# A change to a kernel

A Trainium2 kernel in raw Bass. Each change is traced through the code before it is run; then its result is given, and at the end why.

## The inputs

From the reference program:

~~~python
D_MODEL = 1024
BATCH = 1
SEQ = 512
DEPTH = 1
D_PLE = 256
HEAD_DIM = 64
ROPE_DIM = HEAD_DIM // 4
ROPE_THETA = 500000.0
N_HEADS_A = 8
N_HEADS_B = 8
WIDTH_A = N_HEADS_A * HEAD_DIM
WIDTH_B = N_HEADS_B * HEAD_DIM
N_IDX_HEADS = 8
IDX_DIM = 64
TOPK_MAX = 256
Q_BLOCK = 128
EPS = 1e-6
NEG = -1e30
SPLITS = (WIDTH_A, HEAD_DIM, HEAD_DIM, WIDTH_A,
          N_IDX_HEADS * IDX_DIM, IDX_DIM, N_IDX_HEADS,
          WIDTH_B, WIDTH_B, WIDTH_B, N_HEADS_B, WIDTH_B)
D_IN = sum(SPLITS)
ROPE_THETA_2 = 10000.0
BLOCK = 128
SWA_HEADS = 8
SWA_KV_HEADS = 2
SWA_GROUP = SWA_HEADS // SWA_KV_HEADS
WINDOW = 128
MLA_HEADS = 8
MLA_NOPE_DIM = 64
MLA_ROPE_DIM = 32
MLA_V_DIM = 64
MLA_QK_DIM = MLA_NOPE_DIM + MLA_ROPE_DIM
Q_LORA_RANK = 384
KV_LORA_RANK = 256
D_FF = -(-8 * D_MODEL // (3 * 256)) * 256
IN_WIDTH = int(sum(IN_SIZES))
IN_OFFSETS = [int(v) for v in np.cumsum(IN_SIZES)[:-1]]
_drawn_inputs = setup_inputs
def setup_inputs(seed=0):
    out = dict(first_inputs(seed))
    for name, value in second_inputs(seed + 1).items():
        if name != "x":
            out[name + "_2"] = value
    return out
def setup_inputs(seed=0):
    import zlib
    import numpy as np
    out = dict(_drawn_inputs(seed))
    spreads = {}
    factors = {'g_post': 4.427,
     'g_ple': 4.707,
     'mix_norm_g_2': 8.0,
     'swa_sinks_2': 182.463,
     'q_norm_g_2': 8.0,
     'kv_norm_g_2': 8.0,
     'ffn_norm_g_2': 5.708,
     'final_norm_g_2': 23.931}
    for name, (base, spread) in spreads.items():
        noise = np.random.default_rng([zlib.crc32(name.encode()), seed]).standard_normal(out[name].shape)
        drawn = base * np.exp(spread * noise) if base else spread * noise
        out[name] = __import__('jax').numpy.asarray(drawn.astype(out[name].dtype))
    for name, factor in factors.items():
        out[name] = (out[name] * factor).astype(out[name].dtype)
    return out
~~~

## The kernel

This version passes the check below. Parts that the changes do not touch are left out, as marked.

~~~python
from contextlib import ExitStack
import numpy as np
import concourse.bass as bass
from concourse import mybir
F32 = mybir.dt.float32
F32R = mybir.dt.float32r
BF16 = mybir.dt.bfloat16
ALU = mybir.AluOpType
ACT = mybir.ActivationFunctionType
P = 128
S = 512
NB = S // P
D = 1024
KD = D // P
DH = 64
# ... lines 16 to 24 left out
DFF = 2816
CH = 2048
# ... lines 27 to 62 left out
    for n, half, freqs in (
        ("1", 8, f(500000.0) ** (-np.arange(8, dtype=f) / f(8))),
        ("2", 32, f(10000.0) ** (-np.arange(0, 64, 2, dtype=f) / f(64))),
        ("3", 16, f(10000.0) ** (-np.arange(0, 32, 2, dtype=f) / f(32))),
    ):
# ... lines 68 to 71 left out
def halves_apart():
    head, half, f = np.meshgrid(np.arange(H), np.arange(2), np.arange(DH // 2), indexing="ij")
    at = S // 2 * (head // 4) + P * half + DH // 2 * (head % 4) + f
# ... lines 75 to 82 left out
def plan_weights():
    chunks, units = [], {}
    def unit(name, rows, per, pieces, heads=1):
        first, n = len(chunks), heads * sum(w for _, _, w in pieces)
        sizes = per if isinstance(per, list) else [per] * (rows // P // per)
        k = 0
        for size in sizes:
            off, ps = 0, []
            for arr, col, w in pieces:
                ps.append((arr, k * P, col, w, off, heads))
                off += w
            assert size * n <= CH
            chunks.append((size, n, ps, k))
            k += size
        units[name] = (first, len(sizes), rows // P, n)
# ... lines 98 to 126 left out
    for i in range(2, 4):
        unit(f"n{i}", D, 4, [(w2, O2_GA + 512 * i, 512)])
    for i in range(2):
        for n, arr in (("za", "w_o_swa_2"), ("zb", "w_o_mla_2")):
            unit(f"{n}{i}", WA, 4, [(arr, 512 * i, 512)])
    for i in range(2):
# ... lines 133 to 139 stand in the diff
          UNITS["kvl"][0], UNITS["kvl"][0] + 1, UNITS["ukv"][0]]
LAST_OF = {f + n - 1: name for name, (f, n, _, _) in UNITS.items()}
# ... lines 142 to 157 left out
def side_steps(unit, groups):
    first, n, _, _ = UNITS[unit]
# ... lines 160 to 163 left out
SIDE_FIRST = {"fox": 8, "dsa": 8, "swa": 10, "mla": 8}
# ... lines 165 to 168 left out
def side_count(name, i):
    first = SIDE_FIRST[name]
    done = first + min(SIDE_ALL - first, max(0, i - SIDE_FROM + 1))
    return done + sum(per * max(0, i - start + 1) for start, per in SIDE_TAIL[name])
def side_end(name, tile):
    step = 12 + 4 * (tile % 2) + 16 * (tile // 2)
    return next(i for i in range(NU + 9) if side_count(name, i) >= step)
PAIR_HI_AT, PAIR_LO_AT = {6: 2, 14: 3}, {6: 2, 14: 3}
# ... lines 177 to 182 stand in the diff
    use = {}
    def fill(stage, banks):
        use[stage] = []
        for b in banks:
            use[stage].append((b, count[b]))
            count[b] += 1
# ... lines 189 to 214 left out
    fill("norm2", [6, 7]); fill("pg0", four); fill("pg1", four)
    fill("norm3", [6, 7])
    fill("sq", four); fill("norm4", [6, 7]); fill("skv", four)
    fill("ql", four); fill("kvl", four)
    fill("t.sk", [4, 5, 6, 7])
    fill("t.cq", [4, 5, 6]); fill("t.ck", [7, 3])
    attention("swa")
    fill("t.kr", [6]); fill("uqn", four); fill("uqr", [4, 5, 6, 7])
    fill("ukn", four); fill("t.mq", [0, 1]); fill("ukv", [4, 5, 6, 7])
    attention("mla")
# ... lines 225 to 233 stand in the diff
    ctx = ExitStack()
    with ctx:
        def sb(name, shape, dt=F32):
            return ctx.enter_context(nc.sbuf_tensor(name, shape, dt))
        def sem(name):
            return ctx.enter_context(nc.semaphore(name))
        def place(name, offset, shape, dt=F32):
            with ExitStack() as st:
                if offset:
                    st.enter_context(nc.sbuf_tensor("below_" + name, [P, int(offset * 256)], F32))
                return st.enter_context(nc.sbuf_tensor(name, shape, dt))
        rT = sb("rT", [P, NB])
        ident = sb("ident", [P, P])
# ... lines 247 to 258 left out
        qs = sb("qs", [P, 2, H])
        lf_parts = sb("lf_parts", [P, 2, NB * H], F32R)
        sb("pad", [P, 40])
        w_raw = sb("w_raw", [P, 2, CH])
        w_hi = sb("w_hi", [P, 2, CH], F32R)
        w_lo = sb("w_lo", [P, 2, CH], F32R)
        aH = sb("aH", [P, KD, S], F32R)
        aL = sb("aL", [P, KD, S], F32R)
        rB = sb("rB", [P, S])
        ssum = sb("ssum", [P, S])
        sq = sb("sq", [P, 2, S])
        cst = place("cst", 106.5, [P, CST_W - P])
        cum_table = place("cum_table", 127, [P, S], F32R)
        xT = place("xT", 0, [P, KD, S])
# ... lines 273 to 333 left out
        gates2 = ([sgN0[:, j, :] for j in range(NB)] + [sgN1[:, j, :] for j in range(NB)]
                  + [sq[:, 0, :], sq[:, 1, :], ssum[:], sgN2[:]] + [sgN3[:, j, :] for j in range(NB)])
        uH2, uL2 = place("uH2", 40, [P, KD, S], F32R), place("uL2", 56, [P, KD, S], F32R)
# ... lines 337 to 347 stand in the diff
            return cst[:, o - P:o - P + w]
        def rope_tab(name, half):
# ... lines 350 to 354 left out
        w_hi_ready, w_lo_ready, w_used = sem("w_hi_ready"), sem("w_lo_ready"), sem("w_used")
# ... lines 356 to 380 left out
        p_hi_ready, p_lo_ready = sem("p_hi_ready"), sem("p_lo_ready")
        x_new, y_ready = sem("x_new"), sem("y_ready")
# ... lines 383 to 389 stand in the diff
        dve_step, act_step = sem("dve_step"), sem("act_step")
        first_half_hi = sem("first_half_hi")
        last_gate, last_y, last_square = sem("last_gate"), sem("last_y"), sem("last_square")
        rows_moved = sem("rows_moved")
# ... lines 394 to 399 stand in the diff
            return (qbT, kbT)[part][:, j, :].bitcast(F32R)
        def att_done(name):
            b, n = USE[name + ".o"][H - 1]
            return emptied[b], n + 1
        def wait_filled(eng, stage, i):
            b, n = USE[stage][i]
            eng.wait_ge(filled[b], n + 1)
        def wait_emptied(eng, stage, i):
            b, n = USE[stage][i]
            eng.wait_ge(emptied[b], n + 1)
        def bank_of(stage, i):
            return bank[USE[stage][i][0]]
        def empties(ins, stage, i):
            ins.then_inc(emptied[USE[stage][i][0]], 1)
        def wait_used(eng, c):
            if c in LAST_OF:
                wait_filled(eng, LAST_OF[c], len(USE[LAST_OF[c]]) - 1)
            else:
                eng.wait_ge(w_used, sum(1 for i in range(c + 1) if i not in LAST_OF))
# ... lines 419 to 425 left out
        def p_views(a, i, pt, part):
            h, b = a.units[i]
            at = [p_place(a, h, kb, b) for kb in p_order(a, h, b)]
# ... lines 429 to 438 left out
        def qi_ready(eng, part_, k):
            steps_ready, chunks_ready = ((qi_hi, w_hi_ready), (qi_lo, w_lo_ready))[part_]
            if k % 4 == 3:
                eng.wait_ge(chunks_ready, k // 4 + 1)
            else:
                eng.wait_ge(steps_ready, 3 * (k // 4) + k % 4 + 1)
        def qi_done(ins, part_, k):
            steps_ready, chunks_ready = ((qi_hi, w_hi_ready), (qi_lo, w_lo_ready))[part_]
            ins.then_inc(chunks_ready if k % 4 == 3 else steps_ready, 1)
        def summed(n, j):
            return 8 * (n - 1) + j - (1 if n > 3 or j == 8 and n == 3 else 0)
# ... lines 450 to 455 stand in the diff
            landed.append(total[c % 2])
        block = ctx.enter_context(nc.Block())
        @block.sync
        def _(sp_):
            sp_.dma_start(gv[:], dram["gains"]).then_inc(gains_landed, 16)
            xv = dram["xT"].rearrange("(k p) t -> p k t", p=P)
            def load(c):
                if c >= 2:
                    sp_.wait_ge(w_hi_ready, c - 1)
                    sp_.wait_ge(w_lo_ready, c - 1)
                per, n, ps, _ = CHUNKS[c]
                v = w_view(w_raw, c)
                for arr, r0, c0, w, off, heads in ps:
# ... lines 469 to 475 left out
                    sp_.dma_start(v[:, :, off:off + w], src).then_inc(w_landed[c % 2], 16)
            def load_cum(h):
                sp_.dma_start(cB[:, h % 2, :], cum_dram[h:h + 1, :].broadcast_to([P, S])).then_inc(cum_landed[h % 2], 16)
            def stack_head(h):
                sp_.wait_ge(pair_hi_ready, 2 * (h // 2) + 2)
                sp_.wait_ge(pair_lo_ready, 2 * (h // 2) + 2)
                r = slice(DH * (h % 2), DH * (h % 2) + DH)
                hi, lo = ([f(p, h // 2)[r, :] for p in range(2)] for f in (pair_hi, pair_lo))
# ... lines 484 to 487 left out
            arr, _, c0, w, _, _ = CHUNKS[0][2][0]
# ... lines 489 to 497 left out
            for c in range(2, len(CHUNKS)):
# ... lines 499 to 502 left out
                if c == UNITS["vb"][0]:
                    wait_emptied(sp_, "cum", 0)
                    sp_.dma_start(cum_dram, cT[:, :]).then_inc(cum_stored, 16)
                    sp_.wait_ge(cum_stored, 16)
# ... lines 507 to 511 left out
                if c == UNITS["qa"][0]:
                    for h in range(2, H):
                        wait_emptied(sp_, "fox.l", NB * (h - 1) - 1)
                        load_cum(h)
                        stack_head(h)
                if c == UNITS["wo0"][0] + 1:
                    sp_.wait_ge(u_lo_ready, 16)
                    sp_.dma_start(xT[:], xv).then_inc(x_back, 16)
                if c == UNITS["ya0"][0]:
                    sp_.wait_ge(u_lo_ready, 8)
                    sp_.dma_start(pr[:], dram["pT"].rearrange("(k p) t -> p k t", p=P)).then_inc(p_landed, 16)
                if c == UNITS["skv"][0]:
                    sp_.wait_ge(x_new, 16)
                    sp_.dma_start(x_dram, xT[:].rearrange("p k t -> p (k t)")).then_inc(x_stored, 16)
                    wait_filled(sp_, "wo1", NB - 1)
                    sp_.dma_start(rot[:].rearrange("p c t -> p (c t)"), dram["rot"]).then_inc(rot_landed, 16)
# ... lines 528 to 540 stand in the diff
        def _(pool):
            pool.memset(ones[:], 1.0).then_inc(ones_ready, 1)
            next_chunk = [2]
            pool.wait_ge(w_lo_ready, 2)
            def lo_through(c_end):
                for c in range(next_chunk[0], min(c_end + 1, len(CHUNKS))):
                    n = CHUNKS[c][0] * CHUNKS[c][1]
                    if c == UNITS["pg0"][0] + 1:
                        pool.wait_ge(x_new, 5)
                    if c == UNITS["sq"][0] + 1:
                        pool.wait_ge(w_landed[c % 2], landed[c])
                        wait_used(pool, c - 2)
                        for q in range(2):
                            at = slice(q * n // 4, (q + 1) * n // 4)
# ... lines 555 to 558 left out
                    if c in BY_DVE:
                        pool.wait_ge(w_lo_ready, c + 1)
                        next_chunk[0] = c + 1
                        continue
                    pool.wait_ge(w_hi_ready, c + 1)
                    pool.tensor_tensor(out=w_lo[:, c % 2, 0:n], in0=w_raw[:, c % 2, 0:n],
                                       in1=w_hi[:, c % 2, 0:n].bitcast(F32), op=ALU.subtract).then_inc(w_lo_ready, 1)
# ... lines 566 to 572 left out
            def lo_quarter(c, q):
                n = CHUNKS[c][0] * CHUNKS[c][1] // 4
                at = slice(q * n, q * n + n)
                if q == 0:
                    pool.wait_ge(w_hi_ready, c + 1)
                ins = pool.tensor_tensor(out=w_lo[:, c % 2, at], in0=w_raw[:, c % 2, at],
# ... lines 579 to 628 left out
        def _(act):
            nxt = [2]
            def hi_through(c_end):
                for c in range(nxt[0], min(c_end + 1, len(CHUNKS))):
                    n = CHUNKS[c][0] * CHUNKS[c][1]
                    act.wait_ge(w_landed[c % 2], landed[c])
                    if c >= 2:
                        wait_used(act, c - 2)
                    act.activation(w_hi[:, c % 2, 0:n], w_raw[:, c % 2, 0:n], ACT.Copy).then_inc(w_hi_ready, 1)
                    nxt[0] = c + 1
            def ahead(unit):
                first, n, _, _ = UNITS[unit]
                hi_through(first + n)
            def evac(stage, i, dst, src=None, scale=1.0):
                wait_filled(act, stage, i)
                src = bank_of(stage, i)[:] if src is None else src
                empties(act.activation(dst, src, ACT.Copy, scale=scale), stage, i)
# ... lines 646 to 665 left out
            def silu(g, j):
                wait_emptied(act, ("ga", "gb")[g], j)
                t = (gA, gB)[g][:, j, :]
                act.activation(t, t, ACT.Silu).then_inc(gate_ready, 1)
# ... lines 670 to 954 left out
            for i in range(8):
                o = (oA, oB)[i // 4]
                act.wait_ge(*att_done("swa" if i < 4 else "mla"))
                act.activation(uH2[:, i, :], o[:, i % 4, :], ACT.Copy).then_inc(u_hi_ready, 1)
                if i == 3:
                    ahead("za0")
            for q in range(8, 16):
                gate_sigmoid(2, q)
            ahead("zb0")
            sums_high(8, yA2, z_hi, "zb1", "wp0")
            for j in range(KD):
                if j % 4 == 0:
                    ahead(f"wp{j // 4}")
                wait_emptied(act, f"wp{j // 4}", j % 4)
                act.activation(aH[:, j, :], xT[:, j, :], ACT.Copy, scale=gv[:, GV["ffn"] + j:GV["ffn"] + j + 1]).then_inc(a_hi_ready, 1)
# ... lines 970 to 997 stand in the diff
            steps, ropes = [0], [0]
            def link(ins):
                steps[0] += 1
                ins.then_inc(dve_step, 1)
                dve.wait_ge(dve_step, steps[0])
            def once_low(dst, hi, src):
                splits[0] += 1
                dve.wait_ge(split_hi, splits[0])
                dve.tensor_tensor(out=dst, in0=src, in1=hi.bitcast(F32), op=ALU.subtract).then_inc(split_lo, 1)
            def mult(o, a, b):
                return dve.tensor_tensor(out=o, in0=a, in1=b, op=ALU.mult)
            def add_sq(n, j):
                dve.wait_ge(sq_ready, 8 * (n - 1) + j + 1)
                if j == 0:
                    if n > 1:
                        wait_filled(dve, f"norm{n - 1}", 0)
                    dve.tensor_copy(ssum[:], sq[:, 0, :]).then_inc(sum_ready, 1)
                else:
                    dve.wait_ge(sum_ready, summed(n, j))
                    dve.tensor_tensor(out=ssum[:], in0=ssum[:], in1=sq[:, j % 2, :], op=ALU.add).then_inc(sum_ready, 1)
# ... lines 1018 to 1054 left out
            def evac(stage, i, dst, src=None):
                wait_filled(dve, stage, i)
                empties(dve.tensor_copy(dst, bank_of(stage, i)[:] if src is None else src), stage, i)
# ... lines 1058 to 1115 left out
            def low_half(c, q):
# ... lines 1117 to 1123 left out
                ins = dve.tensor_tensor(out=w_lo[:, c % 2, at], in0=w_raw[:, c % 2, at],
# ... lines 1125 to 1272 left out
                    gate_tile("m1", i - 5, gates1[NB + i - 5])
# ... lines 1274 to 1290 left out
            def residual(n, gname, after, gnext):
                for j in range(9):
                    if j < 8:
                        g = gv[:, GV[gname] + j:GV[gname] + j + 1]
                        rows = bank_of("norm3", 1)[:] if n == 2 else rB[:]
                        ins = dve.scalar_tensor_tensor(out=tmp[:, j % 2, :], in0=oT[:, j, :], scalar=g, in1=rows,
# ... lines 1297 to 1427 left out
            for i in range(8):
# ... lines 1429 to 1432 left out
                dve.tensor_tensor(out=uL2[:, i, :], in0=o[:, i % 4, :], in1=uH2[:, i, :].bitcast(F32),
                                  op=ALU.subtract).then_inc(u_lo_ready, 1)
            blend(8, ("za", "zb"), yA2, yB2, z_hi, z_lo, gates2)
            dve.wait_ge(x_back, 32)
            for j in range(9):
                if j < 8:
                    wait_filled(dve, f"wp{j // 4}", j % 4)
                    empties(dve.tensor_tensor(out=xT[:, j, :], in0=bank_of(f"wp{j // 4}", j % 4)[:], in1=xT[:, j, :],
                                              op=ALU.add), f"wp{j // 4}", j % 4)
                if j >= 1:
# ... lines 1443 to 1477 stand in the diff
                b, n = USE[stage][i]
                if n:
                    pe.wait_ge(emptied[b], n)
                return bank[b]
            def fills(ins, stage, i):
                ins.then_inc(filled[USE[stage][i][0]], 1)
            def gemm(unit, in_hi, in_lo, token_major, in_ready=None, between=None, k_first=0, by_rows=False):
                first, n_chunks, _, _ = UNITS[unit]
                for c in range(first, first + n_chunks):
                    if c != first + n_chunks - 1 or by_rows:
                        for k in range(CHUNKS[c][0]):
                            if between and CHUNKS[c][3] + k == UNITS[unit][2] - 1:
                                between()
                            last = CHUNKS[c][3] + k == UNITS[unit][2] - 1
# ... lines 1492 to 1497 left out
            def part(unit, c, j, in_hi, in_lo, token_major, in_ready, k_first, k0, k1, turn=(ROUNDED, REST)):
                first, n_chunks, total, n = UNITS[unit]
                if k0 == 0 and j == 0 and ROUNDED in turn:
                    pe.wait_ge(w_hi_ready, c + 1)
# ... lines 1502 to 1505 left out
                wh, wl = w_view(w_hi, c), w_view(w_lo, c)
                for k in range(k0, k1):
                    kk = CHUNKS[c][3] + k
# ... lines 1509 to 1514 left out
                    if token_major:
                        tok = slice(j * P, (j + 1) * P)
                        o = out_b[:, 0:n]
                        pairs = {ROUNDED: ((ah[:, tok], wh[:, k, :]), (ah[:, tok], wl[:, k, :])), REST: ((al[:, tok], wh[:, k, :]),)}
                    else:
                        col = slice(j * P, (j + 1) * P)
# ... lines 1521 to 1533 left out
            def norm(n, busy=0):
# ... lines 1535 to 1540 left out
                if n == 3:
                    keep_busy(open_bank("sq", 0), 1)
                    for b in range(NB):
                        if b % 2 == 0:
                            pe.wait_ge(*((last_square, 1), (sq_ready, 24))[b // 2])
                        ins = pe.matmul(o[:, b:b + 1], sq[:, 1, b * P:(b + 1) * P], ones[:, 0:1], start=False, stop=True,
                                        skip_group_check=True)
# ... lines 1548 to 1563 left out
            def attention(name, scores, values, sc_, pt, v_stage=None):
                a = ATT[name]
                for i in range(NU + LAG_PV + 1):
                    if i < NU:
# ... lines 1568 to 1577 left out
                        if name == "fox":
                            ins = pe.matmul(o[:, b * P:(b + 1) * P], ident16[:], diag16[:], start=False, stop=True,
                                            skip_group_check=True)
# ... lines 1581 to 1694 left out
            for jb in range(NB):
                later = cum_table[:, 0:S - jb * P]
# ... lines 1697 to 1706 left out
            first = UNITS["gb"][0]
# ... lines 1708 to 1771 left out
            first = UNITS["ukv"][0]
# ... lines 1773 to 1782 left out
                      lambda h, kb: mvS[:, kb, h, :, :], sc2, pT2, "ukv")
            for n, u in enumerate(("za0", "zb0", "za1", "zb1")):
# ... lines 1785 to 1790 stand in the diff
                    part("f0", first, j, aH, aL, False, a_ready(3), 0, k, k + 1)
            norm(5)
            for j in range(NB):
# ... lines 1794 to 1826 stand in the diff
def kernel(**inputs):
    import concourse.bacc as bacc
# ... lines 1829 to 1833 left out
    arrays["final_norm_g_2"] = np.ascontiguousarray(np.asarray(inputs["final_norm_g_2"]).reshape(1, D))
    arrays["xT"] = np.ascontiguousarray(np.asarray(inputs["x"])[0].T)
# ... lines 1836 to 1840 left out
    dram = {n: nc.dram_tensor(f"in_{n}", a.shape, mybir.dt.from_np(a.dtype), kind="ExternalInput").ap()
# ... lines 1842 to 1846 left out
~~~

## The check

Each version is built for the chip and then run in the instruction-level simulator with its race detector on. The run must end, and the outputs must be finite and agree with the reference within bounds. A version can fail by a data race, a semaphore race, a deadlock, NaN or inf, wrong values, a read of memory that it has not written, or a refusal by the build. The simulator fills memory that was never written with NaN and refuses most reads of bytes that still belong to an earlier tile.

## Change 1, to the kernel above

~~~diff
--- before.py
+++ after.py
@@ -133,7 +133,6 @@
         unit(f"wp{i}", D, 4, [("w_out_2", 512 * i, 512)])
     for i in range(DFF // 256):
         unit(f"f{i}", D, 4, [("w_gate_2", 256 * i, 256), ("w_up_2", 256 * i, 256)])
-    unit("down", DFF, 2, [("w_down_2", 0, D)])
     return chunks, units
 CHUNKS, UNITS = plan_weights()
 BY_DVE = [UNITS["ga"][0] + 1, UNITS["gb"][0] + 1, UNITS["pg0"][0], UNITS["sq"][0] + 1, UNITS["skv"][0],
@@ -177,6 +176,10 @@
 ROUNDS_KA, ROUNDS_PAIR, ROUNDS_VB, ROUNDS_NEXT = 2, 7, 1, 1
 PT_W = NB * (NB + 1)
 RING = 5
+PAIRS, EARLY, SUMMED, HT = DFF // 256, 9, 9, S // 2
+STEPS = 2 * PAIRS
+FIRST_FOUR = (("p1", 1, 0), ("p6", 3, 3), ("p5", 2, 1), ("p4", 0, 2))
+LAST_THREE = {"p2": (2, 2), "p7": (1, 1), "p3": (0, 3)}
 LAG_R, LAG_T, LAG_HI, LAG_LO, LAG_PV = 2, 4, 4, 5, 8
 def plan_banks():
     count = [0] * 8
@@ -225,9 +228,12 @@
     for i, n in enumerate(("za0", "zb0", "za1", "zb1", "wp0", "wp1")):
         fill(n, ([0, 3, 6, 7], [1, 2, 4, 5])[i % 2])
     fill("f0", four); fill("norm5", [6, 7])
+    fill("xt", [4, 5, 6, 7] * 2)
     for i in range(1, DFF // 256):
         fill(f"f{i}", four)
-    fill("down", list(range(8)))
+    for product, banks in (("p1", (4, 5)), ("p6", (6, 7)), ("p5", (0, 1)), ("p4", (2, 3)),
+                           ("p2", (4, 5)), ("p7", (6, 7)), ("p3", (0, 1))):
+        fill(product, banks)
     return use
 USE = plan_banks()
 def build(nc, dram, out):
@@ -337,11 +343,17 @@
         yA2, yB2 = place("yA2", 72, [P, KD, S]), place("yB2", 88, [P, 2, S])
         zH2, zL2 = place("zH2", 92, [P, NB, S], F32R), place("zL2", 100, [P, NB, S], F32R)
         z_hi, z_lo = ([t[:, j, :] for t in pair for j in range(NB)] for pair in ((zH2, uH2), (zL2, uL2)))
-        NF = DFF // P
-        fH, fL = place("fH", 16, [P, NF, S], F32R), place("fL", 60, [P, NF, S], F32R)
-        fg, fu = place("fg", 104, [P, 2, S]), place("fu", 108, [P, 2, S])
-        gfin = place("gfin", 104, [P, D])
-        xr = xT[:, :, :].rearrange("p a b -> p (a b)").rearrange("p (b d) -> p b d", b=NB)
+        fg, fu = place("fg", 121, [P, 2, S]), place("fu", 125, [P, 2, S])
+        first_hi, first_lo = ([place(f"first_{n}{j}", 16 + 8 * j + at, [P, 4, HT], F32R) for j in range(EARLY)]
+                              for n, at in (("hi", 0), ("lo", 4)))
+        later = [place(f"later{i}", 4 * i, [P, 4, HT]) for i in range(PAIRS - EARLY)]
+        last_raw = place("last_raw", 88, [P, PAIRS, 3, HT])
+        x_turned, xr = place("x_turned", 72, [P, NB, D]), place("xr", 32, [P, NB, D])
+        m1, gfin = place("m1", 48, [P, 2, S]), place("gfin", 52, [P, D])
+        third_raw, t3 = place("third_raw", 8, [P, CH]), place("t3", 4, [P, S])
+        last_hi, last_lo = ([a[:, 4:7, :].rearrange("p k t -> p (k t)").rearrange("p (r q t) -> p r q t", r=2, q=3)[:, r] for r in range(2)]
+                            + [place(f"last_{n}{r}", 56 + 6 * (r - 2) + at, [P, 3, HT], F32R)[:] for r in (2, 3)]
+                            for n, a, at in (("hi", aH, 0), ("lo", aL, 3)))
         oT, eT = yB, yA
         def tab(name):
             o, w = _C[name]
@@ -383,7 +395,13 @@
         ql_sq, ql_r, ql_scaled = sem("ql_sq"), sem("ql_r"), sem("ql_scaled")
         c_hi_ready, c_lo_ready = sem("c_hi_ready"), sem("c_lo_ready")
         kr_split, q_roped = sem("kr_split"), sem("q_roped")
-        ff_act, ff_prod, ff_hi, ff_lo = sem("ff_act"), sem("ff_prod"), sem("ff_hi"), sem("ff_lo")
+        ff_act, ff_done = sem("ff_act"), sem("ff_done")
+        first_split_hi, first_split_lo = sem("first_split_hi"), sem("first_split_lo")
+        last_split_hi, last_split_lo = sem("last_split_hi"), sem("last_split_lo")
+        down_landed = [sem(f"down_landed{i}") for i in range(3)]
+        down_summed, down_hi, down_lo, down_used = sem("down_summed"), sem("down_hi"), sem("down_lo"), sem("down_used")
+        pre_landed, pre_summed, pre_stored = sem("pre_landed"), sem("pre_summed"), sem("pre_stored")
+        tok_stored, tok_back, fin_sum = sem("tok_stored"), sem("tok_back"), sem("fin_sum")
         fin_ready, fin_sq, fin_rms, stored = sem("fin_ready"), sem("fin_sq"), sem("fin_rms"), sem("stored")
         fin_bias, fin_inv = sem("fin_bias"), sem("fin_inv")
         half_scaled = [sem(f"half_scaled{i}") for i in range(2)]
@@ -394,6 +412,8 @@
         rot_landed, q_hi_moved, q_lo_moved = sem("rot_landed"), sem("q_hi_moved"), sem("q_lo_moved")
         x_dram = nc.dram_tensor("x_scratch", (P, KD * S), F32, kind="Internal").ap()
         cum_dram = nc.dram_tensor("cum_scratch", (H, S), F32, kind="Internal").ap()
+        tok_dram = nc.dram_tensor("tok_scratch", (P, NB * D), F32, kind="Internal").ap()
+        sums_dram = nc.dram_tensor("sums_scratch", (SUMMED, P, 2 * D), F32, kind="Internal").ap()
         def pair_hi(part, j):
             return ((tQ, tK), (oddQ, oddK))[j % 2][part][:, :].bitcast(F32R)
         def pair_lo(part, j):
@@ -450,6 +470,27 @@
         def w_view(buf, c):
             per, n, _, _ = CHUNKS[c]
             return buf[:, c % 2, 0:per * n].rearrange("p (k n) -> p k n", n=n)
+        n_chunks = len(CHUNKS)
+        def down_raw(d):
+            return third_raw[:, :] if d % 3 == 0 else w_raw[:, (n_chunks + d % 3 - 1) % 2, :]
+        def down_part(part_, d):
+            if d % 3 == 2:
+                return (aH, aL)[part_][:, 0:4, :].rearrange("p k t -> p (k t)")
+            return (w_hi, w_lo)[part_][:, (n_chunks + d % 3) % 2, :]
+        def down_landed_by(d):
+            return sum(16 if SUMMED <= i < PAIRS else 32 for i in range(d % 3, d + 1, 3))
+        def down_done(eng, n):
+            if n == PAIRS:
+                wait_filled(eng, "p4", 1)
+            else:
+                eng.wait_ge(down_used, n if n < PAIRS else n - 1)
+        def pair_of(d):
+            k = 2 * (d % PAIRS)
+            return dram["w_down_2"][0, k * P:(k + 2) * P, :].rearrange("(k p) n -> p k n", p=P)
+        def first_slot(j):
+            return j if j < EARLY else j - EARLY
+        def first_raw(j):
+            return later[0] if j < EARLY else later[j - EARLY]
         landed, total = [], [0, 0]
         for c, (per, _, ps, _) in enumerate(CHUNKS):
             total[c % 2] += sum(16 * (per if heads > 1 else 1) for _, _, _, _, _, heads in ps) if c >= 2 else 0
@@ -528,13 +569,40 @@
                 if c == UNITS["za0"][0]:
                     wait_emptied(sp_, "mla.o", H - 1)
                     sp_.dma_start(xT[:].rearrange("p k t -> p (k t)"), x_dram).then_inc(x_back, 16)
-                if c == UNITS["down"][0] + 4:
-                    sp_.wait_ge(ff_lo, NF)
+                if c == UNITS["f3"][0]:
+                    for i in range(8):
+                        wait_emptied(sp_, "xt", i)
+                    sp_.dma_start(tok_dram, x_turned[:].rearrange("p b d -> p (b d)")).then_inc(tok_stored, 16)
+            for d in range(STEPS):
+                if d == 0:
+                    sp_.wait_ge(pre_stored, 32 * SUMMED)
+                elif d < 3:
+                    sp_.wait_ge(w_hi_ready, n_chunks - 2 + d)
+                    sp_.wait_ge(w_lo_ready, n_chunks - 2 + d)
+                else:
+                    sp_.wait_ge(down_lo, d - 2)
+                raw, j = down_raw(d), d % PAIRS
+                if SUMMED <= d < PAIRS:
+                    sp_.dma_start(raw.rearrange("p (k n) -> p k n", n=D), pair_of(d)).then_inc(down_landed[d % 3], 16)
+                elif d < PAIRS:
+                    sp_.dma_start(raw[:, 0:S], pair_of(d)[:, 0, 0:S]).then_inc(down_landed[d % 3], 16)
+                    sp_.dma_start(raw[:, S:CH], sums_dram[j, :, S:CH]).then_inc(down_landed[d % 3], 16)
+                else:
+                    first = sums_dram[j, :, 0:S] if j < SUMMED else pair_of(d)[:, 0, S:D]
+                    sp_.dma_start(raw[:, S:D], first).then_inc(down_landed[d % 3], 16)
+                    sp_.dma_start(raw[:, D:CH], pair_of(d)[:, 1, :]).then_inc(down_landed[d % 3], 16)
+                if d == 7:
+                    sp_.wait_ge(tok_stored, 16)
+                    sp_.wait_ge(down_used, 4)
+                    sp_.dma_start(xr[:].rearrange("p b d -> p (b d)"), tok_dram).then_inc(tok_back, 16)
+                if d == 8:
+                    sp_.wait_ge(down_used, 5)
                     sp_.dma_start(gfin[:], dram["final_norm_g_2"].broadcast_to([P, D])).then_inc(small_landed, 16)
-            for b in range(NB):
-                for half in (1, 0):
+            for n in range(NB):
+                b = (n + 2) % NB
+                for half in (0, 1):
                     at = slice(S * half, S * half + S)
-                    sp_.wait_ge(half_scaled[half], b + 1)
+                    sp_.wait_ge(half_scaled[half], n + 1)
                     sp_.dma_start(out[0, b * P:(b + 1) * P, at], xr[:, b, at]).then_inc(stored, 16)
             sp_.wait_ge(stored, 32 * NB)
         @block.gpsimd
@@ -970,28 +1038,88 @@
                 square(5, j, xT[:, j, :])
             hi_through(UNITS["f0"][0] + 1)
             rms(5)
-            for f in range(DFF // 256):
-                ahead(f"f{f}")
+            def x_out(n):
+                for i in range(4 * n, 4 * n + 4):
+                    evac("xt", i, x_turned[:, i % 4, S * n:S * n + S])
+            def first_high(j):
+                if j >= EARLY:
+                    act.wait_ge(down_used, j - EARLY + 1)
+                elif j == 7:
+                    act.wait_ge(tok_stored, 16)
+                act.wait_ge(ff_done, j + 1)
+                act.activation(first_hi[first_slot(j)][:], first_raw(j)[:], ACT.Copy).then_inc(first_split_hi, 1)
+            def last_high(j):
+                if j < 2:
+                    wait_used(act, n_chunks - 1)
+                elif j < 4:
+                    down_done(act, 7)
+                else:
+                    down_done(act, PAIRS + j - 3)
+                act.activation(last_hi[j % 4], last_raw[:, j], ACT.Copy).then_inc(last_split_hi, 1)
+            def down_high(d):
+                if d == 0:
+                    wait_used(act, n_chunks - 2)
+                elif d < 3:
+                    wait_used(act, n_chunks - 1)
+                else:
+                    down_done(act, d - 2)
+                if d % PAIRS >= SUMMED:
+                    act.wait_ge(down_summed, (PAIRS - SUMMED) * (d // PAIRS) + d % PAIRS - SUMMED + 1)
+                else:
+                    act.wait_ge(down_landed[d % 3], down_landed_by(d))
+                at = slice(0 if d < PAIRS else S, CH)
+                act.activation(down_part(0, d)[:, at], down_raw(d)[:, at], ACT.Copy).then_inc(down_hi, 1)
+            def silu(f):
                 for j in range(2):
                     wait_emptied(act, f"f{f}", j)
                     act.activation(fg[:, j, :], fg[:, j, :], ACT.Silu).then_inc(ff_act, 1)
-                for j in range(2):
-                    t = 2 * f + j
-                    act.wait_ge(ff_prod, t + 1)
-                    act.activation(fH[:, t, :], fg[:, j, :], ACT.Copy).then_inc(ff_hi, 1)
-            hi_through(len(CHUNKS) - 1)
-            for b in range(NB):
+            for f in range(PAIRS - 1):
+                hi_through(UNITS[f"f{f}"][0] + 1)
+                if f > 1:
+                    act.wait_ge(pre_stored, 32 * (f - 1))
+                if f:
+                    act.dma_start(third_raw[:].rearrange("p (k n) -> p k n", n=D), pair_of(f - 1)).then_inc(pre_landed, 16)
+                ahead(f"f{f}")
+                if f == 0:
+                    x_out(0)
+                    x_out(1)
+                silu(f)
+                if f < EARLY:
+                    first_high(f)
+                if f:
+                    act.wait_ge(pre_summed, f)
+                    act.dma_start(sums_dram[f - 1, :, 0:S], t3[:]).then_inc(pre_stored, 16)
+                    act.dma_start(sums_dram[f - 1, :, S:CH], third_raw[:, S:CH]).then_inc(pre_stored, 16)
+            ahead(f"f{PAIRS - 1}")
+            for d in range(3):
+                down_high(d)
+            silu(PAIRS - 1)
+            for d in range(3, PAIRS):
+                down_high(d)
+                if d == 4 or d == 5:
+                    first_high(EARLY + d - 4)
+                if d >= 7:
+                    last_high(d - 7)
+            for d in range(PAIRS, STEPS):
+                down_high(d)
+                if d == PAIRS + 1:
+                    for i in range(2):
+                        wait_filled(act, "p1", i)
+                        empties(act.activation(m1[:, i, :], bank_of("p1", i)[:], ACT.Copy), "p1", i)
+                if 4 <= d - PAIRS + 1 <= PAIRS - 1:
+                    last_high(d - PAIRS + 1)
+            for n in range(NB):
+                b = (n + 2) % NB
                 for half in range(2):
-                    i = 2 * b + half
-                    wait_filled(act, "down", i)
-                    act.activation(sq[:, half, :], bank_of("down", i)[:], ACT.Square,
+                    act.wait_ge(fin_sum, 2 * n + half + 1)
+                    act.activation(sq[:, half, :], xr[:, b, S * half:S * half + S], ACT.Square,
                                    accum_out=qs[:, half, b:b + 1]).then_inc(fin_sq, 1)
-                act.wait_ge(fin_bias, b + 1)
-                act.wait_ge(fin_sq, 2 * b + 2)
+                act.wait_ge(fin_bias, n + 1)
+                act.wait_ge(fin_sq, 2 * n + 2)
                 act.activation(rT[:, b:b + 1], qs[:, 1, b:b + 1], ACT.Sqrt, scale=1.0 / D,
                                bias=qs[:, 0, 4 + b:5 + b]).then_inc(fin_rms, 1)
-                act.wait_ge(fin_inv, b + 1)
-                act.wait_ge(fin_ready, b + 1)
+                act.wait_ge(fin_inv, n + 1)
+                act.wait_ge(fin_ready, n + 1)
                 act.activation(xr[:, b, 0:S], xr[:, b, 0:S], ACT.Copy, scale=qs[:, 1, 4 + b:5 + b]).then_inc(half_scaled[0], 1)
         @block.vector
         def _(dve):
@@ -1443,35 +1571,142 @@
                     low_x(3, j - 1, "ffn")
                     add_sq(5, j - 1)
             rms(5)
-            for f in range(DFF // 256):
-                if f:
-                    dve.wait_ge(ff_lo, 2 * f)
+            def minus(o, a, b):
+                return dve.tensor_tensor(out=o, in0=a, in1=b, op=ALU.subtract)
+            def plus(o, a, b):
+                return dve.tensor_tensor(out=o, in0=a, in1=b, op=ALU.add)
+            def sums_into(w11, w12, w21, w22):
+                link(minus(w12, w12, w11))
+                link(minus(w22, w22, w12))
+                return minus(w21, w21, w22)
+            def pre_sums(j):
+                dve.wait_ge(pre_landed, 16 * (j + 1))
+                w11, w12, w21, w22 = (third_raw[:, S * i:S * i + S] for i in range(4))
+                minus(t3[:], w22, w12)
+                sums_into(w11, w12, w21, w22).then_inc(pre_summed, 1)
+            def down_sums(d):
+                dve.wait_ge(down_landed[d % 3], down_landed_by(d))
+                w11, w12, w21, w22 = (down_raw(d)[:, S * i:S * i + S] for i in range(4))
+                if d < PAIRS:
+                    sums_into(w11, w12, w21, w22).then_inc(down_summed, 1)
+                else:
+                    minus(w12, w22, w12).then_inc(down_summed, 1)
+            def down_low(d):
+                dve.wait_ge(down_hi, d + 1)
+                at = slice(0 if d < PAIRS else S, CH)
+                minus(down_part(1, d)[:, at], down_raw(d)[:, at], down_part(0, d)[:, at].bitcast(F32)).then_inc(down_lo, 1)
+            def first_low(j):
+                dve.wait_ge(first_split_hi, j + 1)
+                minus(first_lo[first_slot(j)][:], first_raw(j)[:], first_hi[first_slot(j)][:].bitcast(F32)).then_inc(first_split_lo, 1)
+            def last_low(j):
+                dve.wait_ge(last_split_hi, j + 1)
+                minus(last_lo[j % 4], last_raw[:, j], last_hi[j % 4].bitcast(F32)).then_inc(last_split_lo, 1)
+            def gates_out(f):
                 for j in range(2):
                     wait_filled(dve, f"f{f}", j)
                     empties(mult(fg[:, j, :], bank_of(f"f{f}", j)[:], rB[:]), f"f{f}", j)
                 for j in range(2):
                     wait_filled(dve, f"f{f}", 2 + j)
                     empties(mult(fu[:, j, :], bank_of(f"f{f}", 2 + j)[:], rB[:]), f"f{f}", 2 + j)
-                    wait_emptied(dve, f"f{f}", 2 + j)
-                    dve.wait_ge(ff_act, 2 * f + j + 1)
-                    mult(fg[:, j, :], fg[:, j, :], fu[:, j, :]).then_inc(ff_prod, 1)
-                for j in range(2):
-                    t = 2 * f + j
-                    dve.wait_ge(ff_hi, t + 1)
-                    dve.tensor_tensor(out=fL[:, t, :], in0=fg[:, j, :], in1=fH[:, t, :].bitcast(F32),
-                                      op=ALU.subtract).then_inc(ff_lo, 1)
+            def operands(f):
+                raw = first_raw(f)
+                wait_emptied(dve, f"f{f}", 2)
+                dve.wait_ge(ff_act, 2 * f + 1)
+                mult(raw[:, 1:3, :].rearrange("p q t -> p (q t)"), fg[:, 0, :], fu[:, 0, :])
+                wait_emptied(dve, f"f{f}", 3)
+                dve.wait_ge(ff_act, 2 * f + 2)
+                mult(last_raw[:, f, 2, :], fg[:, 1, 0:HT], fu[:, 1, 0:HT])
+                link(mult(raw[:, 0, :], fg[:, 1, HT:S], fu[:, 1, HT:S]))
+                link(plus(raw[:, 2, :], raw[:, 2, :], raw[:, 0, :]))
+                link(minus(raw[:, 3, :], raw[:, 2, :], raw[:, 1, :]))
+                minus(last_raw[:, f, 0, :], last_raw[:, f, 2, :], raw[:, 3, :])
+                minus(last_raw[:, f, 1, :], raw[:, 0, :], raw[:, 3, :]).then_inc(ff_done, 1)
+            for f in range(PAIRS - 1):
+                if f:
+                    pre_sums(f - 1)
+                gates_out(f)
+                if f == 0:
+                    for i in range(8):
+                        wait_filled(dve, "xt", i)
+                operands(f)
+                if f < EARLY:
+                    first_low(f)
+            down_low(0)
+            gates_out(PAIRS - 1)
+            for d in range(1, 3):
+                down_low(d)
+            dve.wait_ge(pre_stored, 32 * SUMMED)
+            operands(PAIRS - 1)
+            for d in range(3, PAIRS):
+                if d >= SUMMED:
+                    down_sums(d)
+                down_low(d)
+                if d == 4 or d == 5:
+                    first_low(EARLY + d - 4)
+                if d >= 7:
+                    last_low(d - 7)
+            for d in range(PAIRS, PAIRS + 2):
+                down_low(d)
+            dve.wait_ge(tok_back, 16)
+            def corner(product, first_token, column):
+                for i in range(2):
+                    at = xr[:, first_token + i, S * column:S * column + S]
+                    wait_filled(dve, product, i)
+                    empties(plus(at, bank_of(product, i)[:], at), product, i)
+            corner("p6", 0, 1)
+            corner("p5", 2, 1)
+            extra = [(t, c, i) for t, c in ((0, 1), (2, 1), (2, 0)) for i in range(2)]
+            for d in range(PAIRS + 2, STEPS):
+                if d - PAIRS >= SUMMED:
+                    down_sums(d)
+                down_low(d)
+                if d == PAIRS + 2:
+                    corner("p4", 2, 0)
+                if 4 <= d - PAIRS + 1 <= PAIRS - 1:
+                    last_low(d - PAIRS + 1)
+                if d == PAIRS + 3:
+                    for i in range(2):
+                        wait_emptied(dve, "p1", i)
+                    for product in ("p6", "p5", "p4"):
+                        wait_emptied(dve, product, 1)
+                if d >= PAIRS + 3 and extra:
+                    first_token, column, i = extra.pop(0)
+                    at = xr[:, first_token + i, S * column:S * column + S]
+                    plus(at, at, m1[:, i, :])
             dve.wait_ge(small_landed, 48)
             low_at, high_at = slice(0, S), slice(S, D)
-            for b in range(NB):
-                dve.wait_ge(fin_sq, 2 * b + 1)
+            def fin_add(n):
+                b, i = (n + 2) % NB, n % 2
+                for half, at in enumerate((low_at, high_at)):
+                    product = "p7" if n < 2 else ("p2", "p3")[half]
+                    wait_filled(dve, product, i)
+                    plus(xr[:, b, at], bank_of(product, i)[:], xr[:, b, at]).then_inc(fin_sum, 1)
+            def fin_gain(n):
+                b = (n + 2) % NB
+                dve.wait_ge(fin_sq, 2 * n + 1)
                 dve.tensor_scalar(qs[:, 0, 4 + b:5 + b], qs[:, 0, b:b + 1], 1.0 / D, EPS,
                                   ALU.mult, ALU.add).then_inc(fin_bias, 1)
-                mult(xr[:, b, low_at], bank_of("down", 2 * b)[:], gfin[:, low_at]).then_inc(fin_ready, 1)
-                dve.wait_ge(fin_rms, b + 1)
+                mult(xr[:, b, low_at], xr[:, b, low_at], gfin[:, low_at]).then_inc(fin_ready, 1)
+            def fin_scale(n):
+                b = (n + 2) % NB
+                dve.wait_ge(fin_rms, n + 1)
                 dve.reciprocal(qs[:, 1, 4 + b:5 + b], rT[:, b:b + 1]).then_inc(fin_inv, 1)
-                dve.wait_ge(fin_inv, b + 1)
-                dve.scalar_tensor_tensor(out=xr[:, b, high_at], in0=bank_of("down", 2 * b + 1)[:], scalar=qs[:, 1, 4 + b:5 + b],
+                dve.wait_ge(fin_inv, n + 1)
+                dve.wait_ge(fin_sum, 2 * n + 2)
+                dve.scalar_tensor_tensor(out=xr[:, b, high_at], in0=xr[:, b, high_at], scalar=qs[:, 1, 4 + b:5 + b],
                                          in1=gfin[:, high_at], op0=ALU.mult, op1=ALU.mult).then_inc(half_scaled[1], 1)
+            fin_add(0)
+            fin_add(1)
+            fin_gain(0)
+            fin_scale(0)
+            fin_gain(1)
+            fin_scale(1)
+            fin_add(2)
+            fin_gain(2)
+            fin_scale(2)
+            fin_add(3)
+            fin_gain(3)
+            fin_scale(3)
         @block.tensor
         def _(pe):
             def open_bank(stage, i):
@@ -1785,6 +2020,12 @@
                 gemm(u, uH2, uL2, False, u_from(None, 16 + 4 * (n % 2)), k_first=4 * (n % 2))
             for n in range(2):
                 gemm(f"wp{n}", z_hi, z_lo, False, u_from(None, 24))
+            def turn_x(n):
+                for i in range(4 * n, 4 * n + 4):
+                    o = open_bank("xt", i)
+                    for j in range(4):
+                        ins = pe.transpose(o[:, j * P:(j + 1) * P], xT[:, 4 * n + j, (i % 4) * P:(i % 4 + 1) * P], ident[:])
+                    fills(ins, "xt", i)
             first = UNITS["f0"][0]
             for k in range(CHUNKS[first][0]):
                 for j in range(NB):
@@ -1794,33 +2035,55 @@
                 part("f0", first + 1, j, aH, aL, False, a_ready(3), 0, 0, CHUNKS[first + 1][0])
                 if j == 1:
                     spread(5)
+                    turn_x(0)
+            turn_x(1)
             for f in range(1, DFF // 256):
                 gemm(f"f{f}", aH, aL, False)
-            for i in (4, 5, 6, 7, 0, 1, 2, 3):
-                b, half = i // 2, i % 2
-                o = open_bank("down", i)
-                for j in range(4):
-                    pe.matmul(o[:, j * P:(j + 1) * P], xT[:, 4 * half + j, b * P:(b + 1) * P], ident[:], start=(j == 0), stop=False,
-                              is_transpose=True, skip_group_check=True)
-            first, n_chunks, _, _ = UNITS["down"]
-            for c in range(first, first + n_chunks):
-                pe.wait_ge(w_hi_ready, c + 1)
-                pe.wait_ge(w_lo_ready, c + 1)
-                wh, wl = w_view(w_hi, c), w_view(w_lo, c)
-                pe.wait_ge(ff_lo, min(2 * (c - first) + 2, NF))
-                per = CHUNKS[c][0]
-                for i in range(8):
-                    b, half = i // 2, i % 2
-                    tok, col = slice(b * P, (b + 1) * P), slice(512 * half, 512 * half + 512)
-                    for k in range(per):
-                        kk = (c - first) * per + k
-                        for m, (l, r) in enumerate(((fH, wh), (fH, wl), (fL, wh))):
-                            ins = pe.matmul(bank_of("down", i)[:], l[:, kk, tok], r[:, k, col],
-                                            start=False, stop=(kk == NF - 1 and m == 2), skip_group_check=True)
-                    if c == first + n_chunks - 1:
-                        fills(ins, "down", i)
-                if c != first + n_chunks - 1:
-                    ins.then_inc(w_used, 1)
+            def product(name, i, d, hi, lo, w_at, start, stop):
+                tok = slice(i * P, (i + 1) * P)
+                col = slice(S * w_at, S * w_at + S)
+                wh, wl = (down_part(part_, d)[:, col] for part_ in range(2))
+                for m, (l, r) in enumerate(((hi, wh), (hi, wl), (lo, wh))):
+                    ins = pe.matmul(bank_of(name, i)[:], l[:, tok], r, start=start and m == 0, stop=stop and m == 2,
+                                    skip_group_check=True)
+                return ins
+            for d in range(PAIRS):
+                pe.wait_ge(down_lo, d + 1)
+                pe.wait_ge(first_split_lo, d + 1)
+                for name, q, w_at in FIRST_FOUR:
+                    hi, lo = first_hi[first_slot(d)][:, q, :], first_lo[first_slot(d)][:, q, :]
+                    for i in range(2):
+                        if d == 0:
+                            open_bank(name, i)
+                        ins = product(name, i, d, hi, lo, w_at, d == 0, d == PAIRS - 1)
+                        if d == PAIRS - 1:
+                            fills(ins, name, i)
+                if d != PAIRS - 1:
+                    ins.then_inc(down_used, 1)
+            def last(name, i, d):
+                q, w_at = LAST_THREE[name]
+                j = d - PAIRS
+                if d == PAIRS:
+                    open_bank(name, i)
+                return product(name, i, d, last_hi[j % 4][:, q, :], last_lo[j % 4][:, q, :], w_at, False, d == STEPS - 1)
+            for d in range(PAIRS, STEPS - 3):
+                pe.wait_ge(down_lo, d + 1)
+                pe.wait_ge(last_split_lo, d - PAIRS + 1)
+                for name in ("p2", "p7", "p3"):
+                    for i in range(2):
+                        ins = last(name, i, d)
+                ins.then_inc(down_used, 1)
+            for i in range(2):
+                for d in range(STEPS - 3, STEPS):
+                    pe.wait_ge(down_lo, d + 1)
+                    pe.wait_ge(last_split_lo, d - PAIRS + 1)
+                    ins = last("p7", i, d)
+                fills(ins, "p7", i)
+            for i in range(2):
+                for name in ("p2", "p3"):
+                    for d in range(STEPS - 3, STEPS):
+                        ins = last(name, i, d)
+                    fills(ins, name, i)
 NAMES = ["w_in", "w_branch_a", "w_branch_b", "w_merge", "w_out", "w_ple", "w_ple_gate", "b_forget",
          "w_in_2", "swa_sinks_2", "w_uq_2", "w_ukv_2", "w_o_swa_2", "w_o_mla_2", "w_out_2", "w_gate_2",
          "w_up_2", "w_down_2"]
~~~

### Trace

1. The diff in order.
 - `down` leaves `plan_weights`; constants `PAIRS`=11, `EARLY`=`SUMMED`=9, `HT`=256, `STEPS`=22 arrive.
 - Banks: `xt` takes 4–7 twice. p1 (4,5), p6 (6,7), p5 (0,1), p4 (2,3), then p2 (4,5), p7 (6,7), p3 (0,1).
 - Buffers replace `fH`/`fL`: `first_*`, `later`, `last_raw`, `x_turned`, `xr`, `m1`, `gfin`, `third_raw`, `t3`, `last_*`.
 - New semaphores and DRAM scratches `tok_dram`, `sums_dram`; new view helpers.
 - SP: token store, 22 weight steps, reordered output. ACT, DVE, PE: a seven-product multiply and a new ending.

2. Is the algebra right? `operands` gives q1=A11, q0=A22, q2=A21+A22=S1, q3=S1−A11=S2, `last_raw` 0=A12−S2, 1=A22−S2=A11−A21, 2=A12. `sums_into` gives w12=T1=B12−B11, w22=T2=B22−T1, w21=B21−T2; `t3`=B22−B12. Products: p1=A11·B11, p6=S2·T2, p5=S1·T1, p4=A22·(B21−T2), p2=A12·B21, p7=(A11−A21)·T3, p3=(A12−S2)·B22. The corners need p1+p2, p1+p6+p5+p3, p1+p6+p7+p4, p1+p6+p7+p5. p2, p7, p3 accumulate over p1, p6, p5 in PSUM; `corner` adds p6, p5, p4, and `extra` adds `m1` at (0,1), (2,1), (2,0). All four sums come out complete.

3. Does `start=False` in `last` add to the old product? At d=0, m=0 the first group starts each bank over all 512 columns, setting the bits. The Trainium skill's PSUM page says ScalarE and VectorE accesses leave the bits alone, so p2 adds to p1. The transposes in `xt` precede that start.

4. SBUF map in KiB: `first` slot j at 16+8j, through 88; `last_raw` 11·3·256·4 = 33792 bytes, 88–121; `fg` 121–125, `fu` 125–129, ending where `cum_table` ends. `x_turned` 72–88 shares slots 7, 8; `xr` 32–48 slots 2, 3; `m1`/`gfin` 48–56 slot 4; `last` 2, 3 at 56–68 share slots 5, 6; `later`, `t3`, `third_raw` share `xT` 0–16.

5. Is `xT` overwritten early? `operands(0)` follows DVE waits on all eight `xt` fills; the `third_raw` load at f=1 follows both `x_out` calls. ACT and DVE reads of `xT` fed `aH`, `aL` and the norm, which PE consumed before those fills. Closed.

6. Slots 7, 8: `first_high(7)` has `act.wait_ge(tok_stored, 16)`, later slots follow on ACT, and the low half waits `first_split_hi`. `xr` load waits `down_used` 4, so d=0..3 are done; `gfin` waits 5; `last_high(2)` and `(3)` wait 7. Slots 0, 1 are reused by j=9, 10 after `down_used` 1, 2. Each count covers the last reader.

7. `later[0]` for f<9: `first_low(f)` waits ACT's split before `operands(f+1)` writes. `operands(9)` leaves it until `first_high(9)`, while `operands(10)` goes to `later[1]`, which shares `t3`; DVE waits `pre_stored` 288 first. ACT makes nine pairs of stores, f=1..9: 288 exactly.

8. `third_raw` in the pre-sums: load f waits `pre_stored` 32(f−1), a full total, then `pre_landed` 16f, then `pre_summed` f. One load is in flight at a time. `t3` is written before the linked sums; the last sum signals, and VectorE is in order. The second and third in-place sums each wait through `link`.

9. Weight steps: semaphore d%3 gets 32, or 16 for d=9, 10, as `down_landed_by` adds. Step d waits `down_lo` d−2, so raw d−3 is consumed. For d=1, 2, waits n_chunks−1 and n_chunks free slots of the last two chunks. Could two DMAs partly satisfy a wait? Both are issued for the same step and the wait asks for their sum; the next on that semaphore follows the low split.

10. Split slots: `down_high(d)` waits `down_done(d−2)`, PE having finished d−3. PE increments 10 times for d=0..9, not at 10, then 8 for 11..18. For n=11 the wait is the p4 fill; n=12 gives 11; n=19 gives 18, the final value. `down_summed` waits 1, 2, 3, 4 for d=9, 10, 20, 21.

11. Does the first pass lock? DVE `down_low(0)` precedes `gates_out(10)`, and ACT `down_high(0)` needs only f10's first chunk used. PE reaches it because `gates_out(9)` emptied f9. `down_high(1)` waits f10's fill, which needs no silu. Then `silu(10)` and `operands(10)` pair off. `first_low(9)` at d=4 meets `first_high(9)`, which needs `down_used` 1. No cycle.

12. Does the middle lock? PE d=11 opens p2 after ACT empties p1 at d=12, and p7, p3 after DVE corners following `down_low(12)`. ACT `down_high(12)` needs `down_used` 10 and its load needs `down_lo` 10, both available. `down_high(14)` needs d=11 done, after those. `last_high(4..10)` runs at d=14..20, waiting the same count as `down_high(d)`.

13. `turn_x(0)` opens banks 6, 7 after the norm; the emptying work comes in `rms(5)`, which precedes `x_out`. `turn_x(1)` waits `x_out(0)`; ACT's preceding `ahead("f0")` needs only f0's first chunk used. SP's f3 stop waits for evacuations that need no later weights. The lines of `rms` are left out, but its stage counts are untouched.

14. The ending. `extra` pops six adds at d=14..19; `down_hi` 21 depends on `down_summed` 3, a later DVE instruction, before `fin_add`. Square waits `fin_sum` 2n+half+1; the low gain multiply waits `fin_sq` 2n+1; the high scale waits `fin_rms`, after both squares. PE fills p7 in both banks first, so DVE reads 6, 7 while PE writes 4, 0, 5, 1. No bank is shared. SP stores in n order against `half_scaled` n+1.

15. Engine legality: ACT-queue DMAs go between SBUF and DRAM; VectorE takes at most one PSUM tensor per add; `aH[:, 4:7]` holds 1536 elements = 2·3·256. All are legal.

16. Forecast: no fault was found. The riskiest access is `xr` reloaded over slots 2, 3 with the second accumulations over live banks; `sp_.wait_ge(down_used, 4)` and `open_bank` on the emptied counts close it. A pass is expected, with some residue in unseen lines and numerical bounds.

Verdict before the run: it passes the check (chance of passing: 84 in 100).

### Result

The version passed the check. It also gave the right result on a Trainium2 chip.

## Why change 1 passed

A near version failed with a data race:

~~~text
RaceCondition: Single-core race (core 0)
READ(xT) without proper synchronization with prior op WRITE(t3) which is DVE instruction #1308, but this READ is only synchronized with DVE instructions through #1306.
Prior Instruction I-5473 : DVE TensorTensor wait:S[pre_landed]>=16 out=[dt.float32@t3_set:[[512, 128], [1, 512]]] in=[dt.float32@third_raw_set+1536:[[2048, 128], [1, 512]], dt.float32@third_raw_set+512:[[2048, 128], [1, 512]]] op=AluOpType.subtract 
[cut]
~~~

From that version to this one (the hunks that bear on the fault; 11 others are left out):

~~~diff
--- before.py
+++ after.py
@@ -1076,16 +1076,19 @@
             for f in range(PAIRS - 1):
                 hi_through(UNITS[f"f{f}"][0] + 1)
+                if f > 1:
+                    act.wait_ge(pre_stored, 32 * (f - 1))
                 if f:
-                    act.wait_ge(pre_stored, 32 * f)
-                act.dma_start(third_raw[:].rearrange("p (k n) -> p k n", n=D), pair_of(f)).then_inc(pre_landed, 16)
+                    act.dma_start(third_raw[:].rearrange("p (k n) -> p k n", n=D), pair_of(f - 1)).then_inc(pre_landed, 16)
                 ahead(f"f{f}")
-                if f < 2:
-                    x_out(f)
+                if f == 0:
+                    x_out(0)
+                    x_out(1)
                 silu(f)
                 if f < EARLY:
                     first_high(f)
-                act.wait_ge(pre_summed, f + 1)
-                act.dma_start(sums_dram[f, :, 0:S], t3[:]).then_inc(pre_stored, 16)
-                act.dma_start(sums_dram[f, :, S:CH], third_raw[:, S:CH]).then_inc(pre_stored, 16)
+                if f:
+                    act.wait_ge(pre_summed, f)
+                    act.dma_start(sums_dram[f - 1, :, 0:S], t3[:]).then_inc(pre_stored, 16)
+                    act.dma_start(sums_dram[f - 1, :, S:CH], third_raw[:, S:CH]).then_inc(pre_stored, 16)
             ahead(f"f{PAIRS - 1}")
             for d in range(3):
@@ -1620,8 +1623,9 @@
                 minus(last_raw[:, f, 1, :], raw[:, 0, :], raw[:, 3, :]).then_inc(ff_done, 1)
             for f in range(PAIRS - 1):
-                pre_sums(f)
+                if f:
+                    pre_sums(f - 1)
                 gates_out(f)
                 if f == 0:
-                    for i in range(4):
+                    for i in range(8):
                         wait_filled(dve, "xt", i)
                 operands(f)
@@ -2017,4 +2021,10 @@
             for n in range(2):
                 gemm(f"wp{n}", z_hi, z_lo, False, u_from(None, 24))
+            def turn_x(n):
+                for i in range(4 * n, 4 * n + 4):
+                    o = open_bank("xt", i)
+                    for j in range(4):
+                        ins = pe.transpose(o[:, j * P:(j + 1) * P], xT[:, 4 * n + j, (i % 4) * P:(i % 4 + 1) * P], ident[:])
+                    fills(ins, "xt", i)
             first = UNITS["f0"][0]
             for k in range(CHUNKS[first][0]):
@@ -2026,15 +2036,8 @@
                 if j == 1:
                     spread(5)
-            def turn_x(n):
-                for i in range(4 * n, 4 * n + 4):
-                    o = open_bank("xt", i)
-                    for j in range(4):
-                        ins = pe.transpose(o[:, j * P:(j + 1) * P], xT[:, 4 * n + j, (i % 4) * P:(i % 4 + 1) * P], ident[:])
-                    fills(ins, "xt", i)
-            turn_x(0)
+                    turn_x(0)
+            turn_x(1)
             for f in range(1, DFF // 256):
                 gemm(f"f{f}", aH, aL, False)
-                if f == 1:
-                    turn_x(1)
             def product(name, i, d, hi, lo, w_at, start, stop):
                 tok = slice(i * P, (i + 1) * P)
~~~

The easiest place to break is the reuse of `xT` (0–16 KiB) as scratch while the transposes into `xt` still read it. `t3` is placed at 4 and holds 512 floats, 2 KiB, so it covers `xT[:, 2, :]`; `third_raw` at 8 covers chunks 4 to 7.

The near version ran `pre_sums(f)` from f=0, ahead of any `wait_filled(dve, "xt", i)`. The message names the write: a DVE subtract into `t3` gated only by `pre_landed>=16`, which is `minus(t3[:], w22, w12)`. The later READ(xT) is ordered with DVE only through #1306, short of #1308. Its engine is cut off; it is likely the PE transpose in `turn_x(0)`, which reads chunks 0 to 3.

Here both transposes are issued before f1's gemm, and nothing overwrites `xT` until they are done. DVE waits for all eight `xt` fills before `operands(0)`, and `pre_sums(f - 1)` starts only at f=1. On ACT, the first load of `third_raw` also comes at f=1, after `x_out(0)` and `x_out(1)` have waited for the same fills. So the first `t3` write follows the last transpose twice over.

The rule, that a read needs proper synchronization with a prior write of the same bytes, comes from the message.

The trace in hindsight. Step 5 decided it, with step 8: all eight `xt` fills precede `operands(0)`, the `third_raw` load follows both `x_out` calls, and `t3` is written only after `pre_landed`. Step 4 lists `t3` among the tiles over `xT`, but step 5 never names its write, and step 16 ranks `xr` as riskiest instead. Recounted: 9 store pairs give 288, `down_used` ends at 18, and `down_summed` is awaited at 1 to 4. Step 13 rested on the left-out `rms`, and step 5 on left-out readers of `xT`. The pass settles the deadlock and numerical-bound doubts for the checked run; the reported correct chip result stands separately.

To carry over. When scratch tiles are laid over a buffer still being transposed, check that the first write of every overlapping tile, small ones such as `t3` included, comes after a wait on the last reader, not merely on its own input's landing.
